# A change to a kernel

A Trainium2 kernel in Tile. Each change is traced through the code before it is run; then its result is given, and at the end why.

## The inputs

From the reference program:

~~~python
D_MODEL = 1024
BATCH = 1
SEQ = 1024
DEPTH = 1
HEAD_DIM = 64
BLOCK = 128
RMS_EPS = 1e-6
SUBLN_EPS = 1e-5
A_HEADS = 4
A_QK = A_HEADS * 2 * HEAD_DIM
A_WIDTH = A_HEADS * 2 * HEAD_DIM
B_HEADS = 8
B_KV_HEADS = 2
B_GROUP = B_HEADS // B_KV_HEADS
B_WIDTH = B_HEADS * HEAD_DIM
B_KV = B_KV_HEADS * HEAD_DIM
WINDOW = 128
C_HEADS = 8
C_WIDTH = C_HEADS * HEAD_DIM
N_BRANCH = 3
SPLITS = (A_QK, A_QK, A_WIDTH, A_WIDTH,
          B_WIDTH, B_KV, B_KV, B_WIDTH,
          C_WIDTH, C_WIDTH, C_WIDTH, C_HEADS, C_WIDTH,
          N_BRANCH * D_MODEL)
D_IN = sum(SPLITS)
kernel_name = "hybrid_diff_swa_fox_gated_block"
_drawn_inputs = setup_inputs
def setup_inputs(seed: int = 0) -> dict:
    key = jax.random.key(seed)
    ks = jax.random.split(key, 16)
    f32 = jnp.float32
    nrm = lambda k, shape: jax.random.normal(k, shape, dtype=f32)
    return {
        "x": nrm(ks[0], (BATCH, SEQ, D_MODEL)),
        "norm_gain": 1.0 + 0.05 * nrm(ks[1], (DEPTH, D_MODEL)),
        "w_in": nrm(ks[2], (DEPTH, D_MODEL, D_IN)) * D_MODEL ** -0.5,
        "b_forget": 0.1 * nrm(ks[3], (DEPTH, C_HEADS)),
        "lambda_q1": 0.1 * nrm(ks[4], (DEPTH, HEAD_DIM)),
        "lambda_k1": 0.1 * nrm(ks[5], (DEPTH, HEAD_DIM)),
        "lambda_q2": 0.1 * nrm(ks[6], (DEPTH, HEAD_DIM)),
        "lambda_k2": 0.1 * nrm(ks[7], (DEPTH, HEAD_DIM)),
        "subln_gain": 1.0 + 0.05 * nrm(ks[8], (DEPTH, 2 * HEAD_DIM)),
        "sinks": 0.5 * nrm(ks[9], (DEPTH, B_HEADS)),
        "w_up_a": nrm(ks[10], (DEPTH, A_WIDTH, D_MODEL)) * A_WIDTH ** -0.5,
        "w_up_b": nrm(ks[11], (DEPTH, B_WIDTH, D_MODEL)) * B_WIDTH ** -0.5,
        "w_up_c": nrm(ks[12], (DEPTH, C_WIDTH, D_MODEL)) * C_WIDTH ** -0.5,
        "w_o": nrm(ks[13], (DEPTH, D_MODEL, D_MODEL)) * D_MODEL ** -0.5,
        "final_gain": 1.0 + 0.05 * nrm(ks[14], (D_MODEL,)),
    }
def setup_inputs(seed=0):
    import zlib
    import numpy as np
    out = dict(_drawn_inputs(seed))
    spreads = {}
    factors = {'b_forget': 5.764,
     'lambda_k1': 7.219,
     'lambda_q2': 7.594,
     'lambda_k2': 2.919,
     'subln_gain': 4.479,
     'sinks': 8.0}
    for name, (base, spread) in spreads.items():
        noise = np.random.default_rng([zlib.crc32(name.encode()), seed]).standard_normal(out[name].shape)
        drawn = base * np.exp(spread * noise) if base else spread * noise
        out[name] = __import__('jax').numpy.asarray(drawn.astype(out[name].dtype))
    for name, factor in factors.items():
        out[name] = (out[name] * factor).astype(out[name].dtype)
    return out
~~~

## The kernel

This version passes the check below. Parts that the changes do not touch are left out, as marked.

~~~python
import math
from contextlib import ExitStack
import concourse.bass as bass
import concourse.tile as tile
from concourse import mybir
from concourse.masks import make_identity
from concourse._compat import with_exitstack
F32 = mybir.dt.float32
F32R = mybir.dt.float32r
AF = mybir.ActivationFunctionType
ALU = mybir.AluOpType
PSUM = bass.MemoryType.PSUM
DRAM = bass.MemoryType.DRAM
P = 128
S = 1024
D = 1024
NK = D // P
NB = S // P
NEG = -1.0e30
QA, KA, VA, GA = 0, 512, 1024, 1536
QB, KB, VB, GB = 2048, 2560, 2688, 2816
QC, KC, VC, FC, GC = 3328, 3840, 4352, 4864, 4872
GM = 5384
SCALE = 0.125
# ... lines 25 to 37 stand in the diff
    nc = tc.nc
    x = x[0]
    out = out[0]
    norm_gain = norm_gain[0]
    w_in = w_in[0].rearrange("(kt p) e -> p kt e", p=P)
    w_o = w_o[0]
    w_up = {"a": w_up_a[0], "b": w_up_b[0], "c": w_up_c[0]}
    const = ctx.enter_context(tc.tile_pool(name="const", bufs=1))
    hp_ = ctx.enter_context(tc.tile_pool(name="hp", bufs=1))
    wp = ctx.enter_context(tc.tile_pool(name="wp", bufs=NW))
    small = ctx.enter_context(tc.tile_pool(name="small", bufs=4))
# ... lines 49 to 59 stand in the diff
    def rsqrt_small(dst, src, n, scale, eps, tag, pool=None):
        pool, nb = (pool, 1) if pool else (small, 4)
        v = pool.tile([P, n], F32, name=tag + "_v", bufs=nb)
# ... lines 63 to 72 left out
    def split(src, hi, lo, act=False):
        if act:
            nc.scalar.copy(hi, src)
        else:
            nc.gpsimd.tensor_scalar(out=hi, in0=src, scalar1=1.0, scalar2=1.0, op0=ALU.mult, op1=ALU.mult)
        nc.gpsimd.tensor_tensor(lo, src, hi.bitcast(F32), ALU.subtract)
    def mm3(ps, w, r, start=True, stop=True, n=4):
        for k in range(n):
            nc.tensor.matmul(ps, w[0][:, k, :], r[0][:, k, :], start=start and k == 0, stop=False)
            nc.tensor.matmul(ps, w[0][:, k, :], r[1][:, k, :], start=False, stop=False)
            nc.tensor.matmul(ps, w[1][:, k, :], r[0][:, k, :], start=False, stop=stop and k == n - 1)
# ... lines 84 to 92 stand in the diff
    nlam = const.tile([P, 1], F32, name="nlam")
    qscale_b = const.tile([P, 4], F32, name="qscale_b")
    for h in range(8):
        nc.vector.memset(qscale_b[64 * (h % 2):64 * (h % 2) + 64, h // 2:h // 2 + 1], SCALE / SLOPES_B[h])
    lf = const.tile([P, NB, 8], F32, name="lf")
    ugains = const.tile([P, 1], F32, name="ugains")
# ... lines 99 to 105 stand in the diff
        return load_st(w_in[:, 4 * i:4 * i + 4, col0:col0 + P])
    def operand(st, act=False):
        wh = wp.tile([P, 4, P], F32R, name="w_hi", bufs=NW)
        wl = wp.tile([P, 4, P], F32R, name="w_lo", bufs=NW)
        split(st, wh, wl, act)
        return wh, wl
    def direct_tile(col0, psum, act=False):
        w = [operand(load_half(col0, i), act) for i in range(2)]
        for c in range(2):
            ps = psum()
            mm3(ps, w[0], hb[0, c], stop=False)
            mm3(ps, w[1], hb[1, c], start=False)
            yield c, ps
    def strassen_pair(col1, col2, tb, psum, pool, act=True):
# ... lines 120 to 122 left out
            t = pool.tile([P, 4, P], F32, name="w_sf", tag="w_sf", bufs=NSF)
# ... lines 124 to 156 left out
        nc.vector.tensor_tensor(u2, v2, u2, ALU.add)
        yield 0, 1, u2
        q = psum()
# ... lines 160 to 169 stand in the diff
            tc.tile_pool(name="ps_m", bufs=5, space=PSUM) as ps_m:
        def psum1():
            return ps_m.tile([P, 512], F32, name="pm")
        with tc.tile_pool(name="xp", bufs=2) as xp:
# ... lines 174 to 177 left out
            def prep(sb, xt):
                hr = xp.tile([P, D], F32, name="hr", bufs=3)
                ss = small.tile([P, 1], F32, name="ss")
# ... lines 181 to 185 left out
                for i in range(2):
                    pt = ps_t.tile([P, 4, P], F32, name="pt")
                    for k in range(4):
                        nc.tensor.transpose(pt[:, k, :], hr[:, (4 * i + k) * P:(4 * i + k + 1) * P], ident)
                    hs = hb[i, j][0][:, :, o * P:(o + 1) * P]
                    ls = hb[i, j][1][:, :, o * P:(o + 1) * P]
# ... lines 192 to 215 stand in the diff
                w = []
                for i in range(2):
                    wh = blk.tile([P, 4, n], F32R, name=f"vw_h{ch}{i}", tag="blk", padded_shape=[P, 4, 512])
                    wl = blk.tile([P, 4, n], F32R, name=f"vw_l{ch}{i}", tag="blk", padded_shape=[P, 4, 512])
                    for k in (0, 2):
                        ws = xp.tile([P, 2, n], F32, name=f"vw_s{ch}", tag="vw_s", bufs=2, padded_shape=[P, 2, 392])
# ... lines 222 to 248 left out
            def late_consts():
                nc.sync.dma_start(sink_bc, sinks[0].partition_broadcast(P))
                nc.vector.tensor_scalar_mul(nsink, sink_bc, -1.0)
# ... lines 252 to 257 stand in the diff
            nc.sync.dma_start(gain, norm_gain.partition_broadcast(P))
            w0 = load_vw(0)
# ... lines 260 to 276 stand in the diff
                lo = qkp.tile([P, 512], F32R, name="qk_lo", bufs=3)
                if isinstance(scale, float):
                    nc.scalar.activation(hi, src, AF.Copy, scale=scale)
                else:
                    nc.scalar.activation(hi, src, AF.Identity, scale=scale)
                nc.vector.scalar_tensor_tensor(lo, src, scale, hi.bitcast(F32), ALU.mult, ALU.subtract)
                for t, v in enumerate((hi, lo)):
# ... lines 284 to 334 stand in the diff
        def load_q(row, m):
            return load_rows(row, m, (0, 1))
        def load_k(row, m):
# ... lines 338 to 343 left out
            ps = ps_s.tile([P, 512], F32, name="sc")
# ... lines 345 to 381 left out
        def transposed(srcs, a=0):
            tp = ps_t2.tile([P, 512], F32, name="tp")
            for o, blk_ in srcs:
                nc.tensor.transpose(tp[:, o:o + P], blk_, ident)
            if a:
                nz[0] += 1
                pt = ptz[nz[0] % 2]
            else:
                pt = at.tile([P, 2, 512], F32R, name="pt", bufs=2)
# ... lines 391 to 397 stand in the diff
                last = t == g
                order = [2 * t + 1, 2 * t] if last else [2 * t, 2 * t + 1]
                def tr(t=t, last=last, order=order):
# ... lines 401 to 406 left out
                def pv(t=t, last=last, order=order):
# ... lines 408 to 410 left out
                    mms = [(lt, st_[t][:, part, 256 * j:256 * j + 256]) for j, kb in enumerate(order)
                           for lt, part in lhs(kb)]
                    for n, (l_, r_) in enumerate(mms):
# ... lines 414 to 419 stand in the diff
        def store_y64(y, n, dst):
            t = at.tile([64, 512], F32, name="y_lo", tag="y_st", bufs=2)
            nc.scalar.copy(t[:, :n], y[64:128, :n])
# ... lines 423 to 448 left out
                ps = ps_s.tile([P, 512], F32, name="sc")
# ... lines 450 to 481 left out
        def part_c(u, hp, hh, g):
# ... lines 483 to 487 left out
            def prep():
                if "ck" not in u:
                    u["ck"] = at.tile([P, S], F32, name="ck", tag="f", bufs=NF)
                    nc.sync.dma_start(u["ck"], cd[h].partition_broadcast(P))
                ck = u["ck"]
                dk = st_["dk"] = at.tile([P, S], F32, name="dk", tag="f", bufs=NF)
                nc.gpsimd.tensor_scalar(out=dk[:, :L], in0=ck[:, :L], scalar1=-1.0, scalar2=ck[:, q0:q0 + 1],
                                        op0=ALU.mult, op1=ALU.add)
                nc.gpsimd.affine_select(out=dk[:, L - P:L], in_=dk[:, L - P:L], pattern=[[-1, P]],
                                        compare_op=ALU.is_ge, fill=NEG, base=0, channel_multiplier=1)
# ... lines 498 to 506 left out
            for i in (2 * g + 1, 2 * g):
                sa += softmax_rows(lambda: u["q"], lambda: u["k"], i, [0] if i < 4 else [0, 512],
                                   lambda k0, n: st_["dk"][:, k0:k0 + n], 1.0, "c", lambda e, r, i=i: done(i, e, r))
            def lhs(kb):
# ... lines 511 to 517 stand in the diff
            es = {}
            def done(m, i, e, r):
# ... lines 520 to 528 left out
            for i in (2 * g, 2 * g + 1):
                L = P * (i + 1)
                for m in range(2):
                    sa += softmax_rows(lambda m=m: u["q"][m], lambda m=m: u["k"][m], i, [0] if i < 4 else [0, 512],
                                       lambda k0, n, L=L: posA[:, S - L + k0:S - L + k0 + n], SLOPES_A[h],
                                       "a%d" % (m + 1), lambda e, r, m=m, i=i: done(m, i, e, r))
            def lhs(kb):
# ... lines 536 to 544 stand in the diff
        def load_b(u, kv):
            if kv == 0:
                vb["v"] = load_v(0)
            r = slice(20 * P + 64 * kv, 20 * P + 64 * kv + 64)
            u["k"] = []
            for t in range(2):
                tg = ("e", NE) if kv and t else ("f", NF)
                k = at.tile([P, S], F32R, name=f"kb{kv}{t}", tag=tg[0], bufs=tg[1])
                for d in range(2):
                    nc.sync.dma_start(k[64 * d:64 * d + 64, :].bitcast(F32), qd[t, r, :])
                u["k"].append(k)
            u["q"] = [load_q(16 + 2 * kv + t, m) for t in range(2) for m in range(2)]
# ... lines 557 to 563 left out
        def load_a(u, h):
            u["v"] = load_v(5 + h)
            u["q"], u["k"] = [None, None], [None, None]
            for m in range(2):
# ... lines 568 to 624 stand in the diff
        for n in range(len(parts) + LAG):
            while ahead < min(n + AHEAD + 1, len(parts)):
# ... lines 627 to 650 left out
            while sa or tv:
# ... lines 652 to 654 left out
                else:
                    c, f = tv.pop(0)
# ... lines 657 to 796 stand in the diff
            j, o = divmod(sb, 4)
            osl = slice(o * P, o * P + P)
# ... lines 799 to 811 stand in the diff
            nc.vector.tensor_tensor(ss, ss2[:, 0:1], ss2[:, 1:2], ALU.add)
            rstd = small.tile([P, 1], F32, name="rstd")
# ... lines 814 to 820 left out
def kernel(**inputs):
# ... lines 822 to 828 left out
    for name in _INS:
        a = _np.ascontiguousarray(inputs[name])
        arrays[f"in_{name}_dram"] = a
        args.append(nc.dram_tensor(f"in_{name}_dram", a.shape, _mybir.dt.from_np(a.dtype), kind="ExternalInput").ap())
    for i, (shape, dtype) in enumerate(_OUTS):
        dt = _mybir.dt.from_np(_np.dtype(dtype))
        args.append(nc.dram_tensor(f"out_{i}_dram", shape, dt, kind="ExternalOutput").ap())
# ... lines 836 to 840 left out
~~~

## The check

Each version is built for the chip and then run in the instruction-level simulator with its race detector on. The run must end, and the outputs must be finite and agree with the reference within bounds. A version can fail by a data race, a semaphore race, a deadlock, NaN or inf, wrong values, a read of memory that it has not written, or a refusal by the build. The simulator fills memory that was never written with NaN and refuses most reads of bytes that still belong to an earlier tile. Tile gives a tile its slot at its first write; tiles of one tag take their slots in the order in which the code first writes them, while other ready work may be reordered; a deadlock over slots is found when the kernel is built. The race detector takes semaphore waits and drains, with what follows from them, as order. Queue order serves between TensorE's matmuls and transposes, except in the row-tile case below; on another engine it does not order a compute instruction's write after an earlier compute instruction's read, whatever the distance. It also counts as data races, when nothing orders them, two engines on one PSUM bank and 32-partition quadrant, reads included; two matmuls from different row tiles of one tiling mode into one bank and quadrant; and two Pool instructions in which different Q7 cores both read or both write the same 16 partitions, the cores being counted from each operand's start partition. A wait on an engine's compute instruction covers its earlier compute instructions. Most reads of SBUF or PSUM bytes last written under another tensor's name are refused, padding included.

## Change 1, to the kernel above

~~~diff
--- before.py
+++ after.py
@@ -25,13 +25,14 @@
 SLOPES_A = [2.0 ** (-2 * (h + 1)) for h in range(4)]
 SLOPES_B = [2.0 ** (-(h + 1)) for h in range(8)]
 LAM_INIT = 0.8 - 0.6 * math.exp(0.0)
-NW, NSF = 4, 4
-NE, NF = 6, 3
+NST, NW, NSF = 6, 3, 4
+NE, NF = 6, 4
 BP, BS, BT, BY = 2, 2, 2, 2
 LAG, AHEAD, TVLAG = 2, 3, 1
-BRANCH = (1, 2, 0)
-EARLY = ([(2, d) for d in range(8)] + [(1, d) for d in (6, 7, 4, 5, 2, 3, 0, 1)] + [(0, d) for d in (6, 7, 4, 5)])[:16]
-FILL_0, FILL_B, FILL_C, FILL_A = 24, 0.8, 0.6, 0.75
+ND = 8
+DIRECT = [(1, d) for d in range(NK - ND, NK)]
+FILL_0, FILL_MAX, FILL_A, FILL_C, FILL_B = 24, 4, 0.75, 0.5, 0.5
+GSTEP, GWAIT = 1.0, 5.0
 @with_exitstack
 def hybrid_block_kernel(ctx, tc, x, norm_gain, w_in, b_forget, lambda_q1, lambda_k1, lambda_q2, lambda_k2,
                         subln_gain, sinks, w_up_a, w_up_b, w_up_c, w_o, final_gain, out):
@@ -49,11 +50,11 @@
     dram = ctx.enter_context(tc.tile_pool(name="dram", bufs=1, space=DRAM))
     vd = dram.tile([S, 9, 2 * P], F32, name="vd")
     qd = dram.tile([2, 21 * P, S], F32, name="qd")
-    td = dram.tile([4, 2, P, 4, 512], F32, name="td")
     cd = dram.tile([8, S], F32, name="cd")
     yd = {b: dram.tile([512, S], F32, name=f"yd_{b}") for b in "abc"}
     gmd = dram.tile([3, NK, P, S], F32, name="gmd")
-    md = {b: dram.tile([NK, P, S], F32, name=f"md_{b}") for b in "bc"}
+    sgd = dram.tile([3, 4, P, S], F32, name="sgd")
+    md = {b: dram.tile([NK, P, S], F32, name=f"md_{b}") for b in "ac"}
     rd = dram.tile([32, P], F32, name="rd")
     ident = const.tile([P, P], F32, name="ident")
     make_identity(nc, ident)
@@ -84,9 +85,7 @@
     hb = {}
     for i in range(2):
         for j in range(2):
-            tg = "h12" if (i, j) == (0, 1) else "h"
-            hb[i, j] = [hp_.tile([P, 4, 512], F32R, name=f"h{i}{j}{t}", tag=tg, bufs=2 if tg == "h12" else 6)
-                        for t in "hl"]
+            hb[i, j] = [hp_.tile([P, 4, 512], F32R, name=f"h{i}{j}{t}", tag="h", bufs=8) for t in "hl"]
     sink_bc = const.tile([P, 8], F32, name="sink_bc")
     nsink = const.tile([P, 8], F32, name="nsink")
     bf_bc = const.tile([P, 8], F32, name="bf_bc")
@@ -99,7 +98,7 @@
     ones = const.tile([P, 2], F32, name="ones")
     nc.vector.memset(ones, 1.0)
     def load_st(src):
-        st = wp.tile([P, 4, P], F32, name="w_st", bufs=NW)
+        st = wp.tile([P, 4, P], F32, name="w_st", bufs=NST)
         nc.sync.dma_start(st, src)
         return st
     def load_half(col0, i):
@@ -160,10 +159,6 @@
         mm3(q, operand(a22, act), tb[4])
         nc.vector.tensor_tensor(u3, u3, q, ALU.subtract)
         yield 1, 0, u3
-    def load_t(m, tiles):
-        for t in range(2):
-            nc.sync.dma_start(tiles[t].bitcast(F32), td[m - 1, t])
-        return tiles
     v_cols = ([(VB, 128), (FC, 8), (VC, 256)], [(VC + 256, 256), (VA, 128)], [(VA + 128, 384)])
     with tc.tile_pool(name="blk", bufs=8) as blk, \
             tc.tile_pool(name="ps_t", bufs=3, space=PSUM) as ps_t, \
@@ -192,24 +187,32 @@
                     nc.scalar.copy(hs, pt)
                     nc.vector.tensor_tensor(ls, pt, hs.bitcast(F32), ALU.subtract)
                 return hr
-            def t_blocks(o, ha, hbb):
-                tr = [xp.tile([P, 512], F32, name=f"tr{m}", tag="tr", bufs=3) for m in range(3)]
-                nc.gpsimd.tensor_tensor(tr[0], hbb[:, 0:512], ha[:, 0:512], ALU.subtract)
-                nc.gpsimd.tensor_tensor(tr[1], hbb[:, 512:1024], tr[0], ALU.subtract)
-                nc.gpsimd.tensor_tensor(tr[2], hbb[:, 512:1024], hbb[:, 0:512], ALU.subtract)
-                for m in range(4):
-                    if m == 3:
-                        tr.append(xp.tile([P, 512], F32, name="tr3", tag="tr", bufs=3))
-                        nc.gpsimd.tensor_tensor(tr[3], tr[1], ha[:, 512:1024], ALU.subtract)
-                    pt = ps_t.tile([P, 4, P], F32, name="pt")
-                    for k in range(4):
-                        nc.tensor.transpose(pt[:, k, :], tr[m][:, k * P:(k + 1) * P], ident)
-                    th = xp.tile([P, 4, P], F32R, name="th")
-                    tl = xp.tile([P, 4, P], F32R, name="tl")
-                    nc.scalar.copy(th, pt)
-                    nc.vector.tensor_tensor(tl, pt, th.bitcast(F32), ALU.subtract)
-                    for t, src in enumerate((th, tl)):
-                        nc.sync.dma_start(td[m, t, :, :, o * P:(o + 1) * P], src.bitcast(F32))
+            def t_part(o, ms):
+                sl = slice(o * P, o * P + P)
+                def tmp():
+                    return xp.tile([P, 4, P], F32, name="ts", tag="ts", bufs=7)
+                def whole(pair, eng):
+                    r = tmp()
+                    eng.tensor_tensor(r, pair[0][:, :, sl].bitcast(F32), pair[1][:, :, sl].bitcast(F32), ALU.add)
+                    return r
+                def diff(a, b, eng):
+                    r = tmp()
+                    eng.tensor_tensor(r, a, b, ALU.subtract)
+                    return r
+                def put(m, r, eng):
+                    hi, lo = (t[:, :, sl] for t in tb[m])
+                    nc.scalar.copy(hi, r)
+                    eng.tensor_tensor(lo, r, hi.bitcast(F32), ALU.subtract)
+                v, g = nc.vector, nc.gpsimd
+                r12 = whole(hb[0, 1], v)
+                if 2 in ms:
+                    r22 = whole(hb[1, 1], v)
+                    put(3, diff(r22, r12, v), g)
+                    t1 = diff(r12, whole(hb[0, 0], g), v)
+                    put(2, diff(r22, t1, v), g)
+                else:
+                    put(1, diff(r12, whole(hb[0, 0], g), v), g)
+                    put(4, diff(whole(tb[2], v), whole(hb[1, 0], g), v), v)
             def load_vw(ch):
                 parts = v_cols[ch]
                 n = sum(c for _, c in parts)
@@ -252,6 +255,46 @@
                 nc.sync.dma_start(bf_bc, b_forget[0].partition_broadcast(P))
                 nc.sync.dma_start(ugains, subln_gain[0].unsqueeze(1))
                 nc.vector.tensor_scalar_mul(ugains, ugains, 1.0 - LAM_INIT)
+            def forget():
+                lf2 = lf.rearrange("p a b -> p (a b)")
+                az = xp.tile([P, 64], F32, name="az", bufs=1)
+                nc.vector.scalar_tensor_tensor(az, lf2, -1.0, lf2, ALU.mult, ALU.min)
+                ez = xp.tile([P, 64], F32, name="ez", bufs=1)
+                nc.scalar.activation(ez, az, AF.Exp)
+                u = xp.tile([P, 64], F32, name="u1", bufs=1)
+                nc.vector.tensor_scalar_add(u, ez, 1.0)
+                lu = xp.tile([P, 64], F32, name="lu", bufs=1)
+                nc.scalar.activation(lu, u, AF.Ln)
+                nc.vector.tensor_scalar_add(u, u, -1.0)
+                zr = xp.tile([P, 64], F32, name="zr", bufs=1)
+                nc.vector.tensor_scalar(out=zr, in0=u, scalar1=0.0, scalar2=1.0, op0=ALU.is_equal, op1=ALU.mult)
+                nc.vector.tensor_tensor(u, u, zr, ALU.add)
+                nc.vector.reciprocal(az, u)
+                nc.vector.tensor_tensor(lu, lu, az, ALU.mult)
+                nc.vector.tensor_tensor(lu, lu, zr, ALU.add)
+                nc.vector.tensor_tensor(lu, lu, ez, ALU.mult)
+                nc.vector.scalar_tensor_tensor(lf2, lf2, 0.0, lu, ALU.min, ALU.subtract)
+                lfT, cT = (xp.tile([P, S], F32, name=f"fg{t}", tag="hr", bufs=3)[:8, :] for t in range(2))
+                for half in range(2):
+                    pt = ps_t.tile([P, 4, P], F32, name="ptc", tag="pt")
+                    for j in range(4):
+                        nc.tensor.transpose(pt[:8, j, :], lf[:, half * 4 + j, :], ident)
+                    nc.vector.tensor_copy(lfT[:, half * 512:half * 512 + 512], pt[:8].rearrange("p a b -> p (a b)"))
+                nc.vector.tensor_tensor_scan(out=cT, data0=lfT, data1=lfT, initial=0.0, op0=ALU.add, op1=ALU.min)
+                nc.sync.dma_start(cd, cT)
+            def lambdas():
+                lam_t = xp.tile([P, 2], F32, name="lam_t", bufs=1)
+                for j, (a, b) in enumerate(((lambda_q1, lambda_k1), (lambda_q2, lambda_k2))):
+                    la = xp.tile([P, 64], F32, name=f"la{j}", bufs=1)
+                    lb = xp.tile([P, 64], F32, name=f"lb{j}", bufs=1)
+                    nc.sync.dma_start(la, a[0].partition_broadcast(P))
+                    nc.sync.dma_start(lb, b[0].partition_broadcast(P))
+                    nc.vector.tensor_tensor_reduce(out=la, in0=la, in1=lb, op0=ALU.mult, op1=ALU.add, scale=1.0,
+                                                   scalar=0.0, accum_out=lam_t[:, j:j + 1])
+                lam_e = xp.tile([P, 2], F32, name="lam_e", bufs=1)
+                nc.scalar.activation(lam_e, lam_t, AF.Exp)
+                nc.vector.tensor_tensor(nlam, lam_e[:, 1:2], lam_e[:, 0:1], ALU.subtract)
+                nc.vector.tensor_scalar_add(nlam, nlam, -LAM_INIT)
             order = [0, 4, 1, 5, 2, 6, 3, 7]
             xts = {sb: load_x(sb) for sb in order[:2]}
             gain = xp.tile([P, D], F32, name="gain", bufs=1)
@@ -260,17 +303,31 @@
             for sb in order[2:]:
                 xts[sb] = load_x(sb)
             late_consts()
-            hr = {0: prep(0, xts[0]), 4: prep(4, xts[4])}
+            prep(0, xts[0])
+            prep(4, xts[4])
             for n, sb in enumerate(order):
                 v_block(0, *w0, sb)
                 if n + 2 < NB:
-                    hr[order[n + 2]] = prep(order[n + 2], xts[order[n + 2]])
-                if n % 2 == 0:
-                    t_blocks(sb, hr[sb], hr[sb + 4])
-            for ch in (1, 2):
-                w0 = load_vw(ch)
-                for sb in range(NB):
-                    v_block(ch, *w0, sb)
+                    prep(order[n + 2], xts[order[n + 2]])
+            w0 = load_vw(1)
+            for sb in range(NB):
+                v_block(1, *w0, sb)
+                if sb == 1:
+                    lambdas()
+                if sb == 3:
+                    forget()
+            w0 = load_vw(2)
+            tb = {}
+            for m in (2, 3):
+                tb[m] = [blk.tile([P, 4, 512], F32R, name=f"t{m}{t}", tag="blk") for t in range(2)]
+            for sb in range(NB):
+                v_block(2, *w0, sb)
+                if sb % 2:
+                    t_part(sb // 2, (2, 3))
+            for m in (1, 4):
+                tb[m] = [blk.tile([P, 4, 512], F32R, name=f"t{m}{t}", tag="blk") for t in range(2)]
+            for o in range(4):
+                t_part(o, (1, 4))
         with tc.tile_pool(name="qkp", bufs=2, reuse_waits="tile") as qkp:
             def spill(row, scale, c, src):
                 hi = qkp.tile([P, 512], F32R, name="qk_hi", bufs=3)
@@ -284,51 +341,150 @@
                     nc.sync.dma_start(qd[t, row * P:row * P + P, c * 512:c * 512 + 512], v.bitcast(F32))
             for c, ps in direct_tile(KB, psum1, True):
                 spill(20, 1.0, c, ps)
-            tb = {m: load_t(m, [blk.tile([P, 4, 512], F32R, name=f"t{m}{t}", tag="blk") for t in range(2)])
-                  for m in (2, 3, 1, 4)}
-            tiles = [(QB + t * P, qscale_b[:, t:t + 1], 16 + t) for t in range(4)]
+            def silu(row):
+                def put(c, src):
+                    sg = qkp.tile([P, 512], F32, name="sg", tag="qk_hi", bufs=3)
+                    nc.scalar.activation(sg, src, AF.Sigmoid)
+                    nc.vector.tensor_tensor(sg, src, sg, ALU.mult)
+                    nc.sync.dma_start(sgd[row // 4, row % 4, :, c * 512:c * 512 + 512], sg)
+                return put
+            def sigm(bi, d):
+                def put(c, src):
+                    sg = qkp.tile([P, 512], F32, name="sg", tag="qk_hi", bufs=3)
+                    nc.scalar.activation(sg, src, AF.Sigmoid)
+                    nc.sync.dma_start(gmd[bi, d, :, c * 512:c * 512 + 512], sg)
+                return put
+            def qk(row, scale):
+                return lambda c, src: spill(row, scale, c, src)
+            tiles = []
+            for h in range(4):
+                tiles += [(QA + h * P, qk(8 + h, SCALE / SLOPES_A[h])), (KA + h * P, qk(12 + h, 1.0))]
             for hp in range(4):
-                tiles += [(QC + hp * P, SCALE, hp), (KC + hp * P, 1.0, 4 + hp)]
-            for h in range(4):
-                tiles += [(QA + h * P, SCALE / SLOPES_A[h], 8 + h), (KA + h * P, 1.0, 12 + h)]
-            for n in range(0, 20, 2):
+                tiles += [(QC + hp * P, qk(hp, SCALE)), (KC + hp * P, qk(4 + hp, 1.0))]
+            tiles += [(QB + t * P, qk(16 + t, qscale_b[:, t:t + 1])) for t in range(4)]
+            for bi, col in enumerate((GA, GB, GC)):
+                tiles += [(col + t * P, silu(4 * bi + t)) for t in range(4)]
+            tiles += [(GM + (bi * NK + d) * P, sigm(bi, d)) for bi in (0, 2, 1) for d in range(NK)
+                      if (bi, d) not in DIRECT]
+            for n in range(0, len(tiles), 2):
                 for j, c, src in strassen_pair(tiles[n][0], tiles[n + 1][0], tb, psum1, qkp):
-                    spill(tiles[n + j][2], tiles[n + j][1], c, src)
+                    tiles[n + j][1](c, src)
+    cur = {}
+    yg = {}
+    ready = {"d": True, "a": False, "c": False, "b": False}
+    def direct_item(bi, d):
+        w = []
+        def pre1():
+            sts = [load_half(GM + bi * D + d * P, i) for i in range(2)]
+            w.append(operand(sts[0]))
+            w.append(sts[1])
+        def pre2():
+            w[1] = operand(w[1])
+        def run():
+            for c in range(2):
+                ps = cur["psum"]()
+                for i in range(2):
+                    for k in range(4):
+                        f, l = i == 0 and k == 0, i == 1 and k == 3
+                        r = hb[i, c]
+                        nc.tensor.matmul(ps, w[i][0][:, k, :], r[0][:, k, :], start=f, stop=False)
+                        nc.tensor.matmul(ps, w[i][0][:, k, :], r[1][:, k, :], start=False, stop=False)
+                        nc.tensor.matmul(ps, w[i][1][:, k, :], r[0][:, k, :], start=False, stop=l)
+                        if l:
+                            gr = wp.tile([P, 512], F32, name="gr", tag="w_st", bufs=NST)
+                            nc.scalar.copy(gr, ps)
+                            nc.sync.dma_start(gmd[bi, d, :, c * 512:c * 512 + 512], gr)
+                        yield
+        return "d", pre1, pre2, run
+    def row_tile(src):
+        t = wp.tile([P, 512], F32, name="row", tag="w_st", bufs=NST)
+        nc.sync.dma_start(t, src)
+        return t
+    def up_item(br, d, prev=None):
+        bi = "abc".index(br)
+        w = []
+        def pre1():
+            upw = w_up[br].rearrange("(kt p) d -> p kt d", p=P)
+            w.append(operand(load_st(upw[:, :, d * P:d * P + P]), br != "a"))
+        def run():
+            sig = [row_tile(gmd[bi, d, :, c * 512:c * 512 + 512]) for c in range(2)]
+            if (bi, d) in DIRECT:
+                for t in sig:
+                    nc.scalar.activation(t, t, AF.Sigmoid)
+            for c in range(2):
+                sl = slice(c * 512, c * 512 + 512)
+                if prev:
+                    pm = row_tile(md[prev][d, :, sl])
+                ps = cur["psum"]()
+                y = yg[br][c]
+                for k in range(4):
+                    nc.tensor.matmul(ps, w[0][0][:, k, :], y[0][:, k, :], start=k == 0, stop=False)
+                    nc.tensor.matmul(ps, w[0][0][:, k, :], y[1][:, k, :], start=False, stop=False)
+                    nc.tensor.matmul(ps, w[0][1][:, k, :], y[0][:, k, :], start=False, stop=k == 3)
+                    if k == 3:
+                        nc.vector.tensor_tensor(sig[c], ps, sig[c], ALU.mult)
+                        if prev:
+                            (nc.vector if br == "b" else nc.gpsimd).tensor_tensor(sig[c], sig[c], pm, ALU.add)
+                        if br == "b":
+                            cur["merge"](d, c, sig[c])
+                        else:
+                            nc.sync.dma_start(md[br][d, :, sl], sig[c])
+                    yield
+        return br, pre1, lambda: None, run
+    def fillers():
+        started = 0
+        for n, (need, pre1, pre2, run) in enumerate(queue):
+            while not ready[need]:
+                yield False
+            if started <= n:
+                pre1()
+                pre2()
+                started = n + 1
+            for m, _ in enumerate(run()):
+                if m == 0 and n + 1 < len(queue) and ready[queue[n + 1][0]]:
+                    queue[n + 1][1]()
+                    started = n + 2
+                yield True
+            if started > n + 1:
+                queue[n + 1][2]()
+    queue = [direct_item(bi, d) for bi, d in DIRECT]
+    queue += [up_item("a", d) for d in range(NK)] + [up_item("c", d, "a") for d in range(NK)]
+    queue += [up_item("b", d, "c") for d in range(NK)]
+    filler = fillers()
+    owed = [0.0]
+    def fill(n):
+        owed[0] += n
+        while owed[0] >= 1:
+            owed[0] -= 1
+            if not next(filler, False):
+                owed[0] = min(owed[0], FILL_MAX)
+                break
+    def gate_tiles(br):
+        yg[br] = [[hp_.tile([P, 4, 512], F32R, name=f"yg_{br}{c}{t}", tag="h", bufs=8) for t in range(2)]
+                  for c in range(2)]
+    def gate(br, t, c, act=False):
+        sl = slice(c * 512, c * 512 + 512)
+        yt = row_tile(yd[br][t * P:t * P + P, sl])
+        if br == "a":
+            rb = row_tile(rd[t * NB + 4 * c:t * NB + 4 * c + 4, :].rearrange("a b -> (a b)").partition_broadcast(P))
+            nc.vector.scalar_tensor_tensor(yt, yt, ugains, rb, ALU.mult, ALU.mult)
+        sg = row_tile(sgd["abc".index(br), t, :, sl])
+        nc.vector.tensor_tensor(yt, yt, sg, ALU.mult)
+        split(yt, yg[br][c][0][:, t, :], yg[br][c][1][:, t, :], True)
     with tc.tile_pool(name="at", bufs=2, reuse_waits="tile") as at, \
             tc.tile_pool(name="ps_p", bufs=BP, space=PSUM, reuse_waits="tile") as ps_p, \
             tc.tile_pool(name="ps_s", bufs=BS, space=PSUM, reuse_waits="tile") as ps_s, \
             tc.tile_pool(name="ps_t2", bufs=BT, space=PSUM, reuse_waits="tile") as ps_t2, \
             tc.tile_pool(name="ps_y", bufs=BY, space=PSUM, reuse_waits="tile") as ps_y, \
             tc.manual_schedule(engines={mybir.EngineType.PE}):
-        def fillers():
-            for bi, d in EARLY:
-                w = [operand(load_half(GM + BRANCH[bi] * D + d * P, i)) for i in range(2)]
-                for c in range(2):
-                    ps = ps_p.tile([P, 512], F32, name="pj")
-                    for i in range(2):
-                        for k in range(4):
-                            f, l = i == 0 and k == 0, i == 1 and k == 3
-                            r = hb[i, c]
-                            nc.tensor.matmul(ps, w[i][0][:, k, :], r[0][:, k, :], start=f, stop=False)
-                            nc.tensor.matmul(ps, w[i][0][:, k, :], r[1][:, k, :], start=False, stop=False)
-                            nc.tensor.matmul(ps, w[i][1][:, k, :], r[0][:, k, :], start=False, stop=l)
-                            if l:
-                                gr = at.tile([P, 512], F32, name="gr", tag="y_st", bufs=2)
-                                nc.scalar.copy(gr, ps)
-                                nc.sync.dma_start(gmd[bi, d, :, c * 512:c * 512 + 512], gr)
-                            yield
-        filler = fillers()
-        owed = [0.0]
-        def fill(n):
-            owed[0] += n
-            while owed[0] >= 1:
-                owed[0] -= 1
-                next(filler, None)
+        def psum2():
+            return ps_p.tile([P, 512], F32, name="pj")
+        cur["psum"] = psum2
         def load_rows(row, m, parts):
             r = slice(row * P + 64 * m, row * P + 64 * m + 64)
             ts = [None, None]
             for c in (1, 0):
-                ts[c] = at.tile([P, 512], F32R, name="qk", tag="qk", bufs=18)
+                ts[c] = at.tile([P, 512], F32R, name="qk", tag="qk", bufs=16)
                 for d, t in enumerate(parts):
                     nc.sync.dma_start(ts[c][64 * d:64 * d + 64, :].bitcast(F32), qd[t, r, c * 512:c * 512 + 512])
             return ts
@@ -391,7 +547,7 @@
             nc.scalar.copy(pt[:, 0, a:], tp[:, a:])
             nc.vector.tensor_tensor(pt[:, 1, a:], tp[:, a:], pt[:, 0, a:].bitcast(F32), ALU.subtract)
             return pt
-        def pv_pair(g, w, lhs, nmm, done):
+        def pv_pair(g, w, lhs, nmm, done, finish=lambda: None):
             st_ = {}
             ta, va = [], []
             for t in range(g + 1):
@@ -414,6 +570,7 @@
                         nc.tensor.matmul(y[:, :256], l_, r_, start=t == 0 and n == 0, stop=last and n == len(mms) - 1)
                     if last:
                         done(y)
+                        finish()
                 ta.append((0.44, tr))
                 va.append((0.107 * 2 * nmm, pv))
             return ta, va
@@ -511,7 +668,8 @@
                 lt = u["v"][:, kb, P * hh:P * hh + P]
                 return [(lt, 0), (lt, 1)]
             ta, va = pv_pair(g, w, lhs, 2, lambda y: store_y64(y, 256, yd["c"][h * 64:h * 64 + 64,
-                                                                               g * 256:g * 256 + 256]))
+                                                                               g * 256:g * 256 + 256]),
+                             lambda: gates("c", 3.0) if (h, g) == (7, 0) else None)
             return sa, ta, va, prep
         def part_a(u, h, g):
             w = {}
@@ -536,9 +694,22 @@
                 v = u["v"]
                 return [(v[:, kb, 0:P], 0), (v[:, kb, 0:P], 1), (v[:, kb, P:2 * P], 0)]
             def store(y):
-                ya = at.tile([P, 256], F32, name="ya", tag="y_st", bufs=2, padded_shape=[P, 512])
-                nc.scalar.copy(ya, y[:, :256])
-                nc.sync.dma_start(yd["a"][h * P:h * P + P, g * 256:g * 256 + 256], ya)
+                ya = at.tile([P, 512], F32, name="ya", tag="y_st", bufs=2)
+                nc.scalar.copy(ya[:, :256], y[:, :256])
+                nc.sync.dma_start(yd["a"][h * P:h * P + P, g * 256:g * 256 + 256], ya[:, :256])
+                nc.gpsimd.tensor_tensor(ya[:, 256:], ya[:, :256], ya[:, :256], ALU.mult)
+                def sums():
+                    pn = psum2()
+                    for i in range(2):
+                        nc.tensor.matmul(pn[:, 2 * i:2 * i + 2], ya[:, 256 + i * P:256 + i * P + P], ones, start=True,
+                                         stop=True)
+                    o = h * NB + 2 * g
+                    nc.vector.tensor_copy(ssa[:, o:o + 2], pn[:, 0:4].rearrange("p (a b) -> p a b", b=2)[:, :, 0])
+                after(2.0, sums)
+                if h == 3 and g == 0:
+                    after(3.0, head_rstd)
+                    after(6.0, head_store)
+                    gates("a", 12.0)
             ta, va = pv_pair(g, w, lhs, 3, store)
             return sa, ta, va, lambda: None
         vb = {}
@@ -568,57 +739,53 @@
                 u["q"][m] = load_q(8 + h, m)
                 u["k"][m] = load_k(12 + h, m)
         parts = []
-        for kv in range(2):
+        for h in range(4):
             u = {}
-            parts += [((lambda u=u, kv=kv: load_b(u, kv)) if i == 0 else None, "b", part_b(u, kv, i)) for i in range(NB)]
+            parts += [((lambda u=u, h=h: load_a(u, h)) if g == 3 else None, "a", part_a(u, h, g)) for g in (3, 2, 1, 0)]
         for hp in range(4):
             for hh in range(2):
                 u = {}
                 parts += [((lambda u=u, hp=hp, hh=hh: load_c(u, hp, hh)) if g == 3 else None, "c", part_c(u, hp, hh, g))
                           for g in (3, 2, 1, 0)]
-        for h in range(4):
+        for kv in range(2):
             u = {}
-            parts += [((lambda u=u, h=h: load_a(u, h)) if g == 3 else None, "a", part_a(u, h, g)) for g in (3, 2, 1, 0)]
-        def forget():
-            lf2 = lf.rearrange("p a b -> p (a b)")
-            az = at.tile([P, 64], F32, name="az", tag="s64", bufs=7, padded_shape=[P, 64])
-            nc.vector.scalar_tensor_tensor(az, lf2, -1.0, lf2, ALU.mult, ALU.min)
-            ez = at.tile([P, 64], F32, name="ez", tag="s64", bufs=7, padded_shape=[P, 64])
-            nc.scalar.activation(ez, az, AF.Exp)
-            u = at.tile([P, 64], F32, name="u1", tag="s64", bufs=7, padded_shape=[P, 64])
-            nc.vector.tensor_scalar_add(u, ez, 1.0)
-            lu = at.tile([P, 64], F32, name="lu", tag="s64", bufs=7, padded_shape=[P, 64])
-            nc.scalar.activation(lu, u, AF.Ln)
-            nc.vector.tensor_scalar_add(u, u, -1.0)
-            zr = at.tile([P, 64], F32, name="zr", tag="s64", bufs=7, padded_shape=[P, 64])
-            nc.vector.tensor_scalar(out=zr, in0=u, scalar1=0.0, scalar2=1.0, op0=ALU.is_equal, op1=ALU.mult)
-            nc.vector.tensor_tensor(u, u, zr, ALU.add)
-            nc.vector.reciprocal(az, u)
-            nc.vector.tensor_tensor(lu, lu, az, ALU.mult)
-            nc.vector.tensor_tensor(lu, lu, zr, ALU.add)
-            nc.vector.tensor_tensor(lu, lu, ez, ALU.mult)
-            nc.vector.scalar_tensor_tensor(lf2, lf2, 0.0, lu, ALU.min, ALU.subtract)
-            fgt = at.tile([P, 2, S], F32, name="fgt", tag="v")
-            lfT, cT = fgt[:8, 0, :], fgt[:8, 1, :]
-            for half in range(2):
-                pt = ps_t2.tile([P, 4, P], F32, name="ptc", tag="tp")
-                for j in range(4):
-                    nc.tensor.transpose(pt[:8, j, :], lf[:, half * 4 + j, :], ident)
-                nc.vector.tensor_copy(lfT[:, half * 512:half * 512 + 512], pt[:8].rearrange("p a b -> p (a b)"))
-            nc.vector.tensor_tensor_scan(out=cT, data0=lfT, data1=lfT, initial=0.0, op0=ALU.add, op1=ALU.min)
-            nc.sync.dma_start(cd, cT)
-        lam_t = at.tile([P, 2], F32, name="lam_t", tag="s64", bufs=7, padded_shape=[P, 64])
-        for j, (a, b) in enumerate(((lambda_q1, lambda_k1), (lambda_q2, lambda_k2))):
-            la = at.tile([P, 64], F32, name=f"la{j}", tag="s64", bufs=7)
-            lb = at.tile([P, 64], F32, name=f"lb{j}", tag="s64", bufs=7)
-            nc.sync.dma_start(la, a[0].partition_broadcast(P))
-            nc.sync.dma_start(lb, b[0].partition_broadcast(P))
-            nc.vector.tensor_tensor_reduce(out=la, in0=la, in1=lb, op0=ALU.mult, op1=ALU.add, scale=1.0,
-                                           scalar=0.0, accum_out=lam_t[:, j:j + 1])
-        lam_e = at.tile([P, 2], F32, name="lam_e", tag="s64", bufs=7, padded_shape=[P, 64])
-        nc.scalar.activation(lam_e, lam_t, AF.Exp)
-        nc.vector.tensor_tensor(nlam, lam_e[:, 1:2], lam_e[:, 0:1], ALU.subtract)
-        nc.vector.tensor_scalar_add(nlam, nlam, -LAM_INIT)
+            parts += [((lambda u=u, kv=kv: load_b(u, kv)) if i == 0 else None, "b", part_b(u, kv, i)) for i in range(NB)]
+        later = []
+        clock = [0.0]
+        def after(t, f):
+            later.append((clock[0] + t, f))
+        def tick(c):
+            clock[0] += c
+            for e in sorted(later, key=lambda e: e[0]):
+                if e[0] <= clock[0]:
+                    later.remove(e)
+                    e[1]()
+        def gates(br, t):
+            def ok():
+                ready[br] = True
+            after(t, lambda: gate_tiles(br))
+            for n in range(8):
+                after(t + 0.1 + n * GSTEP, lambda n=n: gate(br, n // 2, n % 2))
+            after(t + 8 * GSTEP + GWAIT, ok)
+        ssa = at.tile([P, 32], F32, name="ssa", bufs=1)
+        ra = at.tile([P, 32], F32, name="ra", bufs=1)
+        def head_rstd():
+            v = at.tile([P, 32], F32, name="rs_v", bufs=1)
+            nc.vector.tensor_scalar(out=v, in0=ssa, scalar1=1.0 / P, scalar2=1e-5, op0=ALU.mult, op1=ALU.add)
+            r = at.tile([P, 32], F32, name="rs_r", bufs=1)
+            nc.scalar.activation(r, v, AF.Ln)
+            nc.scalar.activation(r, r, AF.Exp, scale=-0.5)
+            t = at.tile([P, 32], F32, name="rs_t", bufs=1)
+            nc.vector.tensor_tensor(t, r, r, ALU.mult)
+            nc.vector.tensor_tensor(t, t, v, ALU.mult)
+            nc.vector.tensor_scalar(out=t, in0=t, scalar1=-0.5, scalar2=1.5, op0=ALU.mult, op1=ALU.add)
+            nc.vector.tensor_tensor(ra, r, t, ALU.mult)
+        def head_store():
+            pn = psum2()
+            nc.tensor.transpose(pn[:32, :P], ra, ident)
+            raT = at.tile([32, P], F32, name="raT", bufs=1)
+            nc.vector.tensor_copy(raT, pn[:32, :P])
+            nc.sync.dma_start(rd, raT)
         rate = {"b": FILL_B, "c": FILL_C, "a": FILL_A}
         pending_v = []
         ahead = 0
@@ -657,140 +824,42 @@
                     pt_ += c
                 f()
                 fill(c * rate[kind] / 0.65)
-            if n == 10:
-                forget()
-        fill(9999)
+                tick(c * (1 + rate[kind]))
+        tick(1000.0)
     with tc.tile_pool(name="st", bufs=2, reuse_waits="tile") as st, \
             tc.tile_pool(name="ps_3", bufs=8, space=PSUM, reuse_waits="tile") as ps_3:
         def psum3():
             return ps_3.tile([P, 512], F32, name="p3")
-        def gt_tile():
-            return st.tile([P, 512], F32, name="gt", bufs=4)
-        def th_tile(n):
-            return st.tile([P, 4, 512], F32R, name=n, tag="t", bufs=6)
-        tb = {}
-        def load_ts(ms):
-            for m in ms:
-                tb[m] = load_t(m, [hp_.tile([P, 4, 512], F32R, name=f"t12{t}", tag="h12", bufs=2) if m == 4
-                                   else th_tile(f"t{m}{t}") for t in range(2)])
-        nrm = {"y": [None] * 8}
-        def norm_load(n):
-            h, c = divmod(n, 2)
-            ya = nrm["y"][n] = st.tile([P, 512], F32, name="y_n", bufs=1)
-            nc.sync.dma_start(ya, yd["a"][h * P:h * P + P, c * 512:c * 512 + 512])
-            nc.gpsimd.tensor_tensor(ya, ya, ya, ALU.mult)
-        def norm_sums(n):
-            if n == 0:
-                nrm["ss"] = st.tile([P, 32], F32, name="ssa", bufs=1)
-            pn = psum3()
-            for i in range(4):
-                nc.tensor.matmul(pn[:, 2 * i:2 * i + 2], nrm["y"][n][:, i * P:i * P + P], ones, start=True, stop=True)
-            nc.vector.tensor_copy(nrm["ss"][:, 4 * n:4 * n + 4], pn[:, 0:8].rearrange("p (a b) -> p a b", b=2)[:, :, 0])
-            if n < 7:
-                norm_load(n + 1)
-        def norm_rstd():
-            ra = nrm["r"] = st.tile([P, 32], F32, name="ra", bufs=1)
-            rsqrt_small(ra, nrm["ss"], 32, 1.0 / P, 1e-5, "ra", st)
-        def norm_store():
-            pn = psum3()
-            nc.tensor.transpose(pn[:32, :P], nrm["r"], ident)
-            raT = st.tile([32, P], F32, name="raT", bufs=1)
-            nc.vector.tensor_copy(raT, pn[:32, :P])
-            nc.sync.dma_start(rd, raT)
-        hooks = [lambda: norm_load(0)]
+        cur["psum"] = psum3
+        mb = {(i, c): [st.tile([P, 4, 512], F32R, name=f"mb{i}{c}{t}", bufs=1) for t in range(2)]
+              for i in range(2) for c in range(2)}
+        wo = {}
+        def load_wo(i, c, pool, tg, nb):
+            wo[i, c] = [pool.tile([P, 4, 512], F32R, name=f"wo{i}{c}{t}", tag=tg, bufs=nb) for t in range(2)]
+            for k in range(4):
+                r0 = (4 * i + k) * P
+                ws = row_tile(w_o[r0:r0 + P, c * 512:c * 512 + 512])
+                split(ws, wo[i, c][0][:, k, :], wo[i, c][1][:, k, :], True)
+        def merge(d, c, s):
+            i, k = divmod(d, 4)
+            split(s, mb[i, c][0][:, k, :], mb[i, c][1][:, k, :], True)
+        cur["merge"] = merge
+        gate_tiles("b")
         for n in range(8):
-            hooks += [lambda: None, lambda n=n: norm_sums(n)]
-        hooks += [norm_rstd, norm_store]
-        def hook():
-            if hooks:
-                hooks.pop(0)()
-        mb = {}
-        for bi, (br, gcol, mcol) in enumerate((("b", GB, GM + D), ("c", GC, GM + 2 * D), ("a", GA, GM))):
-            yg = {c: [st.tile([P, 4, 512], F32R, name=f"yg{c}{t}", tag="yg", bufs=4) for t in range(2)]
-                  for c in range(2)}
-            def gate(t, c, src):
-                sl = slice(c * 512, c * 512 + 512)
-                yt = st.tile([P, 512], F32, name="yt", bufs=2)
-                nc.sync.dma_start(yt, yd[br][t * P:t * P + P, sl])
-                if br == "a":
-                    rb = gt_tile()
-                    nc.sync.dma_start(rb, rd[t * NB + 4 * c:t * NB + 4 * c + 4, :].rearrange("a b -> (a b)")
-                                      .partition_broadcast(P))
-                    nc.vector.scalar_tensor_tensor(yt, yt, ugains, rb, ALU.mult, ALU.mult)
-                sg = gt_tile()
-                nc.scalar.activation(sg, src, AF.Sigmoid)
-                nc.vector.tensor_tensor(sg, src, sg, ALU.mult)
-                nc.vector.tensor_tensor(sg, sg, yt, ALU.mult)
-                split(sg, yg[c][0][:, t, :], yg[c][1][:, t, :], True)
-            if bi == 0:
-                for t in range(2):
-                    for c, src in direct_tile(gcol + t * P, psum3, True):
-                        gate(t, c, src)
-                    load_ts(((2, 3), (1, 4))[t])
-            for t in (0, 2)[bi == 0:]:
-                hook()
-                for j, c, src in strassen_pair(gcol + t * P, gcol + (t + 1) * P, tb, psum3, st):
-                    gate(t + j, c, src)
-            upw = w_up[br].rearrange("(kt p) d -> p kt d", p=P)
-            def up(d, sig):
-                hook()
-                w = operand(load_st(upw[:, :, d * P:d * P + P]), True)
-                for c in range(2):
-                    sl = slice(c * 512, c * 512 + 512)
-                    ps = psum3()
-                    mm3(ps, w, yg[c])
-                    s = sig[c]
-                    nc.vector.tensor_tensor(s, ps, s, ALU.mult)
-                    if bi:
-                        pm = st.tile([P, 512], F32, name="pm", tag="yt", bufs=2)
-                        nc.sync.dma_start(pm, md["bc"[bi - 1]][d, :, sl])
-                        nc.vector.tensor_tensor(s, s, pm, ALU.add)
-                    if bi < 2:
-                        nc.sync.dma_start(md[br][d, :, sl], s)
-                    else:
-                        i, k = divmod(d, 4)
-                        split(s, mb[i, c][0][:, k, :], mb[i, c][1][:, k, :], True)
-            def early_sig(d):
-                sig = []
-                for c in range(2):
-                    g_ = gt_tile()
-                    nc.sync.dma_start(g_, gmd[bi, d, :, c * 512:c * 512 + 512])
-                    nc.scalar.activation(g_, g_, AF.Sigmoid)
-                    sig.append(g_)
-                return sig
-            if bi < 2:
-                for d in range(0, NK, 2):
-                    if (bi, d) in EARLY:
-                        for j in range(2):
-                            up(d + j, early_sig(d + j))
-                        continue
-                    hook()
-                    sig = [[None, None], [None, None]]
-                    for j, c, src in strassen_pair(mcol + d * P, mcol + (d + 1) * P, tb, psum3, st):
-                        sig[j][c] = gt_tile()
-                        nc.scalar.activation(sig[j][c], src, AF.Sigmoid)
-                    for j in range(2):
-                        up(d + j, sig[j])
-            else:
-                for n, (i, c) in enumerate(((0, 0), (0, 1), (1, 0), (1, 1))):
-                    mb[i, c] = [hp_.tile([P, 4, 512], F32R, name=f"mb{n}{t}", tag="h12", bufs=2) if n == 3
-                                else th_tile(f"mb{n}{t}") for t in range(2)]
-                wo = {}
-                for n, (i, c) in enumerate(((0, 0), (1, 0), (0, 1), (1, 1))):
-                    if n < 3:
-                        wo[i, c] = [hp_.tile([P, 4, 512], F32R, name=f"wo{n}{t}", tag="h", bufs=6) for t in range(2)]
-                for d in range(NK):
-                    up(d, early_sig(d))
-                wo[1, 1] = [st.tile([P, 4, 512], F32R, name=f"wo3{t}", tag="yg", bufs=4) for t in range(2)]
-                for i, c in ((0, 0), (1, 0), (0, 1), (1, 1)):
-                    for k in range(4):
-                        ws = wp.tile([P, 512], F32, name="wo_st", tag="w_st", bufs=NW)
-                        r0 = (4 * i + k) * P
-                        nc.sync.dma_start(ws, w_o[r0:r0 + P, c * 512:c * 512 + 512])
-                        split(ws, wo[i, c][0][:, k, :], wo[i, c][1][:, k, :])
+            gate("b", n // 2, n % 2)
+        ready["b"] = True
+        todo = [lambda: load_wo(0, 0, st, "wo", 4), lambda: load_wo(1, 0, st, "wo", 4),
+                lambda: load_wo(0, 1, hp_, "h", 8), lambda: load_wo(1, 1, hp_, "h", 8)]
+        n = 0
+        for _ in filler:
+            n += 1
+            if n % 24 == 0 and todo:
+                todo.pop(0)()
+        while todo:
+            todo.pop(0)()
         fg = []
         for c in range(2):
-            fg.append(st.tile([P, 512], F32, name="fg", tag="u", bufs=6))
+            fg.append(st.tile([P, 512], F32, name="fg", bufs=2))
             nc.sync.dma_start(fg[c], final_gain[c * 512:c * 512 + 512].partition_broadcast(P))
         for sb in range(NB):
             ssl = slice(sb * P, sb * P + P)
@@ -799,13 +868,13 @@
             xr = []
             ss2 = small.tile([P, 2], F32, name="ss2")
             for c in range(2):
-                t = st.tile([P, 512], F32, name="xr", tag="w_sf", bufs=NSF)
+                t = st.tile([P, 512], F32, name="xr", bufs=4)
                 nc.sync.dma_start(t, x[ssl, c * 512:c * 512 + 512])
                 ps = psum3()
                 for i in range(2):
                     mm3(ps, [m[:, :, osl] for m in mb[i, j]], wo[i, c], start=i == 0, stop=i == 1)
                 nc.vector.tensor_tensor(t, ps, t, ALU.add)
-                sq = gt_tile()
+                sq = st.tile([P, 512], F32, name="sq", bufs=2)
                 nc.scalar.activation(sq, t, AF.Square, accum_out=ss2[:, c:c + 1])
                 xr.append(t)
             ss = small.tile([P, 1], F32, name="ss")
~~~

### Trace

1. Diff inventory, in order.
- Constants: `NST=6`, `NW=3`, `NF=4`, `DIRECT` = (1,0)..(1,7), pacing rates.
- DRAM: `td` goes, `sgd` comes, `md` is now for "a" and "c".
- `hb`: one tag "h", bufs 8. `w_st`: 6 bufs.
- `t_blocks`/`load_t` become `t_part`, which writes `tb` in "blk" directly.
- `forget` and `lambdas` move to `xp`/`ps_t`.
- The strassen list takes 48 tiles: spills, `silu` into `sgd`, `sigm` into `gmd`.
- New top-level filler queue, `gate_tiles`, `gate`, with `row_tile` on tag "w_st".
- `at`: "qk" 16, `ya` [P,512], `sums`, `tick`, `gates`, branch order a, c, b.
- `st`: `mb`, `wo`, rest of the filler, final loop.

2. `t_part` algebra. The old code had T1 = B12-B11, T2 = B22-T1, T3 = B22-B12, T4 = T2-B21. The new code has `put(3, diff(r22, r12))`, `t1 = diff(r12, whole(hb[0,0]))`, `put(2, diff(r22, t1))`, then `put(1, ...)` and `put(4, diff(whole(tb[2]), whole(hb[1,0])))`. These are the same. `sb // 2` for odd sb gives 0, 1, 2, 3, so all 512 columns are written before `(1, 4)` reads `tb[2]`.

3. "blk" slots. Chunks 0, 1, 2 take 4+4+4 of 8. t2/t3 first write after `v_block(2, 1)` and need chunk 1's four, whose readers all precede. t1/t4 come after all chunk 2 blocks. No later reader is required, so no cycle.

4. `forget` at sb==3 of chunk 1: FC lies in `v_cols[0]`, so `lf` is complete for all 8 blocks. `lfT[:8]` is filled in two halves before the scan; `cT` is another "hr" tile. `cd` is written before any part c reads it. `nlam` likewise precedes part a.

5. Strassen list: 8+8+4+12+16 = 48, even. Closures bind through `qk(row, scale)`, `silu(row)`, `sigm(bi, d)`. `sgd[row // 4, row % 4]` matches `gate`'s index. `gmd` for bi 0 and 2 holds sigmoids; bi 1 is raw and `up_item` applies Sigmoid only if in `DIRECT`. Values agree.

6. `w_hi`/`w_lo` with NW=3. A direct item holds 2, the next `pre1` adds 1, and `pre2` runs only after the current item's last matmul is issued. 2+1 = 3; the fourth waits on finished work. This fits.

7. Could yg_a take "h" slots whose hb tiles are still needed by direct items? Eight items of 16 yields make 128. One yield is three 512-column matmuls, about 0.65 of the cost unit. Part a: transposes and PV 40 × 1.082 = 43.3; scores about 31 (their cost lines are left out). 74 × 0.75/0.65 is about 86, plus 24 initially, plus some 8 more by the first gate at +12: near 118.

8. So the last direct item can still be in its second half when `gate("a", 0, 0)` is issued. Its weights are already loaded; it needs only `gr` from w_st. The first gates hold one `yt` each while waiting, and `hb[0,0]`, then `hb[1,0]`, free up as PE proceeds. Six w_st slots leave room, and PE does not depend on the gates until `ready["a"]`. The margin closes it on these estimates.

9. w_st during up items: `sig` 2, `pm` 1, next weight 1, gate 3 at most but transient. `sig[1]` outlives `pm` of c=1, and slots come from a free pool; gates release theirs without filler work once yg slots are free. No cycle.

10. Later "h" turnover: yg_c takes the other four hb slots after the directs; yg_b takes yg_a's four after up a; `wo[0,1]` and `wo[1,1]` take yg_c's. With R leftover c yields (at most 64), step n=72 lies in b items or later, so c is finished in code order.

11. `ya`: squares in columns 256:512, `sums` two ticks later, two "y_st" buffers. Parts a follow one another at more than a tick, so at most about two are pending. `pn` columns 0:4 are written by single start/stop matmuls; only those are read. `ssa` column h*8+2g+i, `rd` row t*8+4c: consistent. `head_rstd` (+3) follows the last `sums` (+2); `head_store` (+6) precedes gates (+12).

12. Does the final loop end? `tick(1000.0)` fires every `ok`, as `gates` schedules directly rather than from a deferred call, so `ready` a and c hold; b is set explicitly. `for _ in filler` terminates.

13. Pool boundary. Part b costs roughly 42 units, about 32 yields, and c becomes ready some way into it, so up c is probably unfinished when `at` and `ps_p` close. If the generator pauses with k at 0, 1 or 2, `ps` is a `ps_p` tile, and its remaining matmuls and the evacuation `tensor_tensor(sig[c], ps, ...)` are issued under `st`. Is that a fault?

14. In code order these last accesses precede the first `psum3()` tile, since the generator finishes `ps` before asking for another, and `gate`, `load_wo` use no PSUM. A tile's release depends on all its accessors, so ps_3's bank would wait for that evacuation. No bytes are in use by both at once. Whether the builder refuses a tile used after its pool closes is not shown, and the Trainium skill does not say; this is the residual risk.

15. Space in `st`: 64 (mb) + 32 (wo) + 4 + 8 + 4 = 112 KiB in the printed tiles. The old one had t 48, yg 32, and u, w_sf, gt, yt, y_n about 34: some 114. `wp` stays 24 KiB (12+6+6), `hp` 64. No growth. `xp` trades tr/th/tl (14 KiB) for ts (14 KiB) plus about 2.4 KiB. `at` gains 4 KiB in "f" and loses 4 in "qk". PSUM is 8 banks in each phase.

16. Operand legality: the GpSimd operations in `put`, `split`, `store` and `up_item` touch SBUF only, as the Trainium skill's PSUM page requires of that engine; PSUM reads are on VectorE and ScalarE.

17. Weighing: dataflow, slots and values close. The riskiest access is the up c PSUM tile carried across the pool change, closed by the order "`ps` finished before `cur["psum"]()` is called again". If it fails, a slot cycle or a refusal around that tile or the "h"/w_st turnover is likeliest. The forecast is a pass with moderate confidence.

Verdict before the run: it passes the check (chance of passing: 62 in 100).

### Result

The version passed the check.

## Why change 1 passed

A near version deadlocked:

~~~text
DeadlockException: Deadlock detected!
Tile dk_10190 (needed by I-10191, InstTensorScalarPtr from kernel.py::651) is waiting for a slot of tag 'f' of pool 'at' (bufs=3); all of that tag's slots are held by ck_9995, kb00_10160, kb01_10163.
Tile sc_10349 (needed by I-10350, InstMatmult from kernel.py::505) is waiting for a slot of tag 'sc' (without tag= or offset=, a tile's tag is its name) of pool 'ps_s' (bufs=2); all of that tag's slots are held by sc_10274, sc_10317.
[cut]
~~~

From that version to this one:

~~~diff
--- before.py
+++ after.py
@@ -27,10 +27,10 @@
 LAM_INIT = 0.8 - 0.6 * math.exp(0.0)
 NST, NW, NSF = 6, 3, 4
-NE, NF = 6, 3
+NE, NF = 6, 4
 BP, BS, BT, BY = 2, 2, 2, 2
 LAG, AHEAD, TVLAG = 2, 3, 1
-ND = 6
+ND = 8
 DIRECT = [(1, d) for d in range(NK - ND, NK)]
-FILL_0, FILL_MAX, FILL_A, FILL_C, FILL_B = 24, 4, 0.75, 0.4, 0.4
+FILL_0, FILL_MAX, FILL_A, FILL_C, FILL_B = 24, 4, 0.75, 0.5, 0.5
 GSTEP, GWAIT = 1.0, 5.0
 @with_exitstack
@@ -485,5 +485,5 @@
             ts = [None, None]
             for c in (1, 0):
-                ts[c] = at.tile([P, 512], F32R, name="qk", tag="qk", bufs=18)
+                ts[c] = at.tile([P, 512], F32R, name="qk", tag="qk", bufs=16)
                 for d, t in enumerate(parts):
                     nc.sync.dma_start(ts[c][64 * d:64 * d + 64, :].bitcast(F32), qd[t, r, c * 512:c * 512 + 512])
~~~

The riskiest place is tag "f" at the turn from branch c to branch b. In `part_c`, `ck` and `dk` take slots of "f". For kv=0, `load_b` takes two more, kb00 and kb01, because its tag is ("f", NF). Loads run ahead of use (`AHEAD` is 3), and `parts` now lists b after c, so both k tiles can be written while the last c head still needs a new `dk`.

The live set is then `ck`, one `dk`, kb00 and kb01: four tiles. The line that keeps this right is `NE, NF = 6, 4`.

The near version had `NF` 3. Its message names the cycle: dk_10190 waits for a slot of "f" held by ck_9995, kb00_10160 and kb01_10163. The k tiles are freed only by branch b, whose scores stand behind branch c's in the fixed PE order; `ck` is freed only when the remaining `dk` tiles are built. The stuck sc_10349 likely follows from the missing `dk`.

With four slots a new `dk` can take over the previous one's. In the earlier kernel 3 sufficed because b came first in `parts`: its k tiles were released by work ahead of c. The rule is Tile's slot rule, a slot taken at first write and held until the last access, shown by the message.

On a chip. No chip run of this version is shown, and a pass in the simulator leaves that open.

The trace in hindsight. The forecast was right. Step 8's "second half" does not follow from step 7: yield 118 of 128 is the sixth of the last item's sixteen. But no step tested tag "f": step 1 lists `NF=4` and the new branch order, and step 15 counts only the 4 KiB gained, so the real risk went unclosed. Step 17 looked for a slot cycle around "h" and w_st; the near version's cycle was in "f". Steps 7, 8 and 13 rest on cost guesses from left-out lines ("about 31", "roughly 42 units"). The pass settles the turnover doubts of steps 8 to 10 and shows that this build accepts whatever PSUM tile use steps 13 and 14 feared; whether a tile really straddled the pools is not shown.

To carry over. When branches that share a slot tag are reordered and loads run ahead, count the tag's tiles live together at each branch boundary, the next branch's preloads included, against its `bufs`.
